# A change to a kernel

A Trainium2 kernel in Tile for eight cores. Each change is traced through the code before it is run; then its result is given, and at the end why.

## The inputs

From the reference program:

~~~python
D_MODEL = 1024
BATCH = 1
SEQ = 256
DEPTH = 2
N_MIXERS = 2
N_NSA_LAYERS = (DEPTH + 1) // 2
N_HG_LAYERS = DEPTH // 2
EPS = 1e-6
ROPE_THETA = 10000.0
NSA_HEADS = 16
NSA_KV_GROUPS = 4
NSA_HPG = NSA_HEADS // NSA_KV_GROUPS
NSA_HEAD_DIM = D_MODEL // NSA_HEADS
NSA_Q_W = NSA_HEADS * NSA_HEAD_DIM
NSA_KV_W = NSA_KV_GROUPS * NSA_HEAD_DIM
NSA_IN = 2 * NSA_Q_W + 6 * NSA_KV_W + 3 * NSA_HEADS
CMP_BLOCK = 32
CMP_STRIDE = 16
CMP_HIDDEN = 4 * NSA_HEAD_DIM
SEL_BLOCK = 64
SEL_TOPK = 16
WINDOW = 512
NSA_QBLOCK = 128
HG_EXPAND = 128
HG_HEADS = D_MODEL // HG_EXPAND
HG_KDIM = HG_EXPAND
HG_VDIM = D_MODEL // HG_HEADS
HG_K_W = HG_HEADS * HG_KDIM
HG_V_W = HG_HEADS * HG_VDIM
HG_IN = 2 * HG_K_W + 2 * HG_V_W
HG_CHUNK = 64
kernel_name = "nsa_hgrn2_interleaved_hybrid"
_drawn_inputs = setup_float32
def setup_float32(seed: int = 0) -> dict:
    key = jax.random.key(0)
    ks = jax.random.split(key, 16)
    nrm = lambda k, shape: jax.random.normal(k, shape, jnp.float32)
    w = lambda k, shape, fan_in: nrm(k, shape) * fan_in ** -0.5
    hd = NSA_HEAD_DIM
    return {
        "x": nrm(ks[0], (BATCH, SEQ, D_MODEL)),
        "norm_w": 1.0 + 0.01 * nrm(ks[1], (DEPTH, D_MODEL)),
        "nsa_w_in": w(ks[2], (N_NSA_LAYERS, D_MODEL, NSA_IN), D_MODEL),
        "nsa_pe_k": 0.02 * nrm(ks[3], (N_NSA_LAYERS, CMP_BLOCK, hd)),
        "nsa_pe_v": 0.02 * nrm(ks[4], (N_NSA_LAYERS, CMP_BLOCK, hd)),
        "nsa_wk1": w(ks[5], (N_NSA_LAYERS, CMP_BLOCK * hd, CMP_HIDDEN), CMP_BLOCK * hd),
        "nsa_wk2": w(ks[6], (N_NSA_LAYERS, CMP_HIDDEN, hd), CMP_HIDDEN),
        "nsa_wv1": w(ks[7], (N_NSA_LAYERS, CMP_BLOCK * hd, CMP_HIDDEN), CMP_BLOCK * hd),
        "nsa_wv2": w(ks[8], (N_NSA_LAYERS, CMP_HIDDEN, hd), CMP_HIDDEN),
        "nsa_w_out": w(ks[9], (N_NSA_LAYERS, NSA_Q_W, D_MODEL), NSA_Q_W),
        "hg_w_in": w(ks[10], (N_HG_LAYERS, D_MODEL, HG_IN), D_MODEL),
        "hg_lb_logits": 0.5 * nrm(ks[11], (DEPTH, HG_K_W)),
        "hg_norm": 1.0 + 0.01 * nrm(ks[12], (N_HG_LAYERS, HG_V_W)),
        "hg_w_out": w(ks[13], (N_HG_LAYERS, HG_V_W, D_MODEL), HG_V_W),
        "final_norm": 1.0 + 0.01 * nrm(ks[14], (D_MODEL,)),
    }
def setup_float32(seed=0):
    import zlib
    import numpy as np
    out = dict(_drawn_inputs(seed))
    spreads = {}
    factors = {'norm_w': 6.819,
     'nsa_pe_k': 8.0,
     'nsa_pe_v': 32.893,
     'hg_norm': 60.462,
     'final_norm': 33.144}
    for name, (base, spread) in spreads.items():
        noise = np.random.default_rng([zlib.crc32(name.encode()), seed]).standard_normal(out[name].shape)
        drawn = base * np.exp(spread * noise) if base else spread * noise
        out[name] = __import__('jax').numpy.asarray(drawn.astype(out[name].dtype))
    for name, factor in factors.items():
        out[name] = (out[name] * factor).astype(out[name].dtype)
    return out
def setup_inputs():
    return {k: jnp.asarray(v).astype(jnp.bfloat16) for k, v in setup_float32(0).items()}
~~~

## The kernel

This version passes the check below. Parts that the changes do not touch are left out, as marked.

~~~python
import numpy as np
import ml_dtypes
import concourse.bass as bass
from concourse import mybir
from concourse.masks import make_identity
from concourse.replica_groups import PhysicalAddress, get_dma_mask_from_physical, logical_to_physical_core_id
AF = mybir.ActivationFunctionType
ALU = mybir.AluOpType
AX = mybir.AxisListType
BF = mybir.dt.bfloat16
F32 = mybir.dt.float32
ET = mybir.EngineType
G8 = [list(range(8))]
NEG = -1.0e30
def input_shard_spec():
    return {}
def _consts():
    p = np.arange(128)
    c = {}
    ident = np.eye(128)
    causal = np.where(p[None, :] <= p[:, None], 0.0, NEG)
    pat = (p[:, None] % 32 == p[None, :] % 32) * 1.0
# ... lines 23 to 39 left out
    cc = np.tile(np.cos(angc), (4, 1)) * 0.125**0.5
    sc = np.concatenate([-np.sin(angc), np.sin(angc)] * 2, 0) * 0.125**0.5
    c["F"] = np.concatenate([rt.reshape(128, -1), cc, sc, (p[:, None] // 32 == np.arange(4)[None, :]) * 1.0], 1).astype(np.float32)
    sel = np.zeros((8, 128, 2, 32))
    for j in range(8):
# ... lines 45 to 48 left out
    c["S"] = sel.reshape(1024, 64).astype(ml_dtypes.bfloat16)
    sumsel = (p[:, None] % 16 == n[None, :]).astype(np.float32)
    vm = np.zeros((128, 2))
    for r in range(32):
        vm[r, r // 16] = 1.0
    M = np.zeros((2, 128, 8, 128))
    D = np.zeros((2, 128, 8, 128))
    for tau in range(2):
        for li in range(8):
            m = 128 >> li
            for a in range(128):
                g = 128 * tau + a
                blk = (g // (2 * m)) * 2 * m
                refi = blk + m - 1
                s = 128 * tau + p
                if g <= refi:
                    M[tau, :, li, a] = (s > g) & (s <= refi)
                    D[tau, a, li, a] = 1.0
                else:
                    M[tau, :, li, a] = (s > refi) & (s <= g)
    assert np.array_equal(M[0, :, 1:], M[1, :, 1:]) and np.array_equal(D[0, :, 1:], D[1, :, 1:])
    fm = np.zeros((128, 5, 32))
    for i, m in enumerate((8, 4, 2, 1)):
        s = p[:, None] % 32
        q = np.arange(32)[None, :]
        fm[:, i] = (s // (2 * m) == q // (2 * m)) & ((s // m) % 2 == 0) & ((q // m) % 2 == 1)
    fm[:, 4] = p[:, None] % 32 == np.arange(32)[None, :]
    bm = np.zeros((128, 4, 32))
    for j in range(4):
        bm[32 * j : 32 * j + 32, j] = 1.0
    c["H"] = np.concatenate([M[0].reshape(128, 1024), M[1][:, 0], fm.reshape(128, 160), bm.reshape(128, 128)], 1).astype(
        ml_dtypes.bfloat16
    )
    assert np.array_equal(D[0], ident[:, None, :] * (1 - M[0]))
    c["B"] = np.concatenate([sumsel, vm], 1).astype(ml_dtypes.bfloat16)
    return c
def kernel(tc, ins, outs):
    with tc.manual_schedule(engines={ET.PE, ET.SP, ET.Activation, ET.DVE}):
        _body(tc, ins, outs)
def _body(tc, ins, outs):
    nc = tc.nc
    C = _consts()
    dA = nc.inline_tensor(C["A"], name="cst_a")
    dF = nc.inline_tensor(C["F"], name="cst_f")
    dS = nc.inline_tensor(C["S"], name="cst_s")
    dH = nc.inline_tensor(C["H"], name="cst_h")
    dB = nc.inline_tensor(C["B"], name="cst_b")
    NF = C["F"].shape[1]
    NH = C["H"].shape[1]
    x = ins["x"]
    W = ins["nsa_w_in"]
    WH = ins["hg_w_in"]
    out = outs[0]
    sy = nc.sync
    act = nc.scalar
    dve = nc.vector
    pool = nc.gpsimd
    pe = nc.tensor
    pid = nc.sync.partition_id()
    grp = pid // 2
    with tc.sbuf_pool(name="sb", bufs=1) as sb, tc.tile_pool(name="ps", bufs=1, space=bass.MemoryType.PSUM) as ps:
        def T(name, shape, dt=BF):
            return sb.tile(list(shape), dt, name=name, tag=name)
        def P(bank, name, shape, dt=F32):
            return ps.tile(list(shape), dt, name=name, tag="bank" + bank)
        xn = T("xn", [128, 2, 1024])
        act.dma_start(out=xn[:, 0, :], in_=x[0, 0:128, :])
        cA = T("cA", [128, 448])
        vec = T("vec", [16, 128])
        act.dma_start(out=vec[:], in_=ins["norm_w"][:, :].rearrange("l (k p) -> (l k) p", p=128))
        ident = T("ident", [128, 128])
        make_identity(nc, ident[:])
        ident = ident[:]
        causal = cA[:, 128:256]
        act.dma_start(out=xn[:, 1, :], in_=x[0, 128:256, :])
        act.preload_act_table_set("natural_log_exp_and_others")
        Wk = W[0].rearrange("(k p) c -> p k c", p=128)
        wqk = T("wqk", [128, 8, 4, 64])
        selt = T("selt", [128, 2, 32])
        for kh in range(2):
            ks_ = slice(4 * kh, 4 * kh + 4)
            sy.dma_start(
                out=wqk[:, ks_, 0:2, :].rearrange("p k a c -> p k (a c)"), in_=Wk[:, ks_, bass.ds(pid * 128, 128)]
            )
            for b in range(2):
                sy.dma_start(out=wqk[:, ks_, 2 + b, :], in_=Wk[:, ks_, bass.ds(grp * 64 + 1536 + 512 * b, 64)])
            if kh == 0:
                sy.dma_start(out=selt[:].rearrange("p a b -> p (a b)"), in_=dS[bass.ds(pid * 128, 128), :])
        cF = T("cF", [128, NF], F32)
        rope = cF[:, 0:256].rearrange("p (t a d) -> p t a d", t=2, a=2)
        csc = cF[:, 256:288].rearrange("p (i n) -> p i n", i=2)
        rmask = cF[:, 288:292]
        wkc = T("wkc", [128, 8, 512])
        sy.dma_start(out=wkc[:, 0:4, :], in_=Wk[:, 0:4, 1024:1536])
        sy.dma_start(out=cF[:], in_=dF[:, :])
        sy.dma_start(out=wkc[:, 4:8, :], in_=Wk[:, 4:8, 1024:1536])
        pev = T("pev", [4, 128])
        for i, nm_ in enumerate(("nsa_pe_k", "nsa_pe_v")):
            sy.dma_start(
                out=pev[2 * i : 2 * i + 2, :],
                in_=ins[nm_][0].rearrange("c d -> (c d)").rearrange("(a r) -> a r", a=2)[:, bass.ds(pid * 128, 128)],
            )
        sy.dma_start(out=cA[:, 128:448], in_=dA[:, 128:448])
        cB = T("cB", [128, 18])
        sy.dma_start(out=cB[:], in_=dB[:, :])
        sumsel = cB[:, 0:16]
        w1 = T("w1", [128, 2, 2, 256])
        for kv, nm_ in enumerate(("nsa_wk1", "nsa_wv1")):
            sy.dma_start(
                out=w1[:, kv, :, :],
                in_=ins[nm_][0].rearrange("(a r) f -> r a f", a=2)[bass.ds(pid * 128, 128), :, :],
            )
        wvz = T("wvz", [128, 8, 262])
        sy.dma_start(out=wvz[:, :, 134:262], in_=Wk[:, :, bass.ds(pid * 128 + 2608, 128)])
        sy.dma_start(out=wvz[:, :, 128:134], in_=Wk[:, :, bass.ds(pid * 6 + 2560, 6)])
        w2 = T("w2", [128, 2, 2, 64])
        for kv, nm_ in enumerate(("nsa_wk2", "nsa_wv2")):
            sy.dma_start(out=w2[:, kv, :, :], in_=ins[nm_][0].rearrange("(a p) f -> p a f", p=128))
        for b in range(2):
            sy.dma_start(out=wvz[:, :, 64 * b : 64 * b + 64], in_=Wk[:, :, bass.ds(grp * 64 + 1792 + 512 * b, 64)])
        wo = T("wo", [128, 8, 1024])
        wov = ins["nsa_w_out"][0].rearrange("(k p) c -> p k c", p=128)
        def load_wo(k):
            return sy.dma_start(out=wo[:, k : k + 2, :], in_=wov[:, k : k + 2, :])
        xs = T("xs", [128, 256])
        for j in range(4):
            sy.dma_start(out=xs[32 * j : 32 * j + 32, :], in_=x[0, bass.ds(pid * 32, 32), 256 * j : 256 * j + 256])
        gated1 = load_wo(0)
        load_wo(2)
        lbl = T("lbl", [128, 2, 128])
        gnb = T("gnb", [128, 128])
        fnb = T("fnb", [128, 256])
        for l in range(2):
            sy.dma_start(out=lbl[:, l, :], in_=ins["hg_lb_logits"][l : l + 1, bass.ds(pid * 128, 128)].to_broadcast([128, 128]))
        lbc = T("lbc", [128, 2])
        for l in range(2):
            sy.dma_start(out=lbc[:, l : l + 1], in_=ins["hg_lb_logits"][l, bass.ds(pid * 128, 128)].unsqueeze(1))
        load_wo(4)
        load_wo(6)
        whg = T("whg", [128, 4, 8, 128])
        WHv = WH[0].rearrange("(k p) c -> p k c", p=128)
        def load_whg(i, off, k0=0, k1=8):
            return sy.dma_start(out=whg[:, i, k0:k1, :], in_=WHv[:, k0:k1, bass.ds(pid * 128 + off, 128)])
        cH = T("cH", [128, NH])
        Mx = cH[:, 0:1024].rearrange("p (l a) -> p l a", l=8)
        M1 = cH[:, 1024:1152]
        fmask = cH[:, 1152:1312].rearrange("p (l a) -> p l a", l=5)
        bmask = cH[:, 1312:1440].rearrange("p (j a) -> p j a", j=4)
        load_whg(0, 1024)
        gated2 = load_whg(1, 0)
        load_whg(3, 2048, 0, 4)
        gated3 = load_whg(3, 2048, 4, 8)
        sy.dma_start(out=cH[:], in_=dH[:, :])
        load_whg(2, 3072)
        sy.dma_start(out=gnb[:], in_=ins["hg_norm"][0:1, bass.ds(pid * 128, 128)].to_broadcast([128, 128]))
        wh = T("wh", [128, 8, 1024])
        whv = ins["hg_w_out"][0].rearrange("(k p) c -> p k c", p=128)
        gated4 = None
        for k in range(0, 8, 2):
            ld = sy.dma_start(out=wh[:, k : k + 2, :], in_=whv[:, k : k + 2, :])
            gated4 = gated4 or ld
        for j in range(4):
            sy.dma_start(
                out=fnb[32 * j : 32 * j + 32, :],
                in_=ins["final_norm"][256 * j : 256 * j + 256].unsqueeze(0).to_broadcast([32, 256]),
            )
        def gate(dma, inst):
            tc.add_manual_dep(
                dma.ins if hasattr(dma, "ins") else dma,
                (inst.ins if hasattr(inst, "ins") else inst).name,
                mybir.DependencyInfo(mybir.DependencyClass.Sync, mybir.DependencyReason.DATA),
                reason="load after the exchange",
            )
        zer = T("zer", [128, 512])
        dve.memset(zer[:], 0.0)
        oal = T("oal", [128, 8, 256])
        dve.memset(oal[:], 0.0)
        epsb = T("epsb", [128, 1], F32)
        pool.memset(epsb[:], 1e-6)
        vbd = T("vbd", [32, 2, 64])
        kbd = T("kbd", [128, 2, 2, 16], F32)
        pool.memset(kbd[:], 0.0)
        klr = T("klr", [128, 2, 2, 4, 2, 16])
        pool.memset(klr[:], 0.0)
        Dx = T("Dx", [128, 128])
        onef = T("onef", [128, 128])
        pool.memset(onef[:], 1.0)
        identf = T("identf", [128, 128], F32)
        pool.tensor_copy(identf[:], ident)
        pool.tensor_scalar(Dx[:], ident, -1.0, None, ALU.mult)
        def warm(n, w=512, bank="H"):
            wjunk = P(bank, "wjunk", [128, 512])
            for _ in range(n):
                pe.matmul(wjunk[:, 0:w], lhsT=zer[:, 0:128], rhs=zer[:, 0:w], start=True, stop=True)
        warm(6)
        xT = [P("ABEF"[i], f"xT{i}", [128, 2, 256], BF) for i in range(4)]
        hi = T("hi", [128, 8, 256])
        lo = T("lo", [128, 8, 256])
        vps = P("G", "vps", [128, 16], BF)
        vT = T("vT", [128, 16], F32)
        ss0 = T("ss0", [128, 2], F32)
        sq = T("sq", [128, 2, 1024])
        ms0 = T("ms0", [128, 2], F32)
        r0 = T("r0", [128, 2], F32)
        nr0 = T("nr0", [128, 2], F32)
        dve.scalar_tensor_tensor(sq[:, 0, :], xn[:, 0, :], 1.0, xn[:, 0, :], ALU.mult, ALU.mult, accum_out=ss0[:, 0:1])
        act.activation(sq[:, 1, :], xn[:, 1, :], AF.Square, accum_out=ss0[:, 1:2])
        for tau in range(2):
            if tau == 1:
                pe.transpose(vps[:], vec[:], ident[0:16, 0:16])
                dve.tensor_copy(vT[:], vps[:])
            for k in (0, 4, 1, 5, 2, 6, 3, 7):
                pe.transpose(xT[k % 4][:, k // 4, 128 * tau : 128 * tau + 128], xn[:, tau, 128 * k : 128 * k + 128], ident)
        qkp = [P("C", "qkp0", [128, 256]), P("D", "qkp1", [128, 256])]
        def qkproj(k):
            src = xT[k % 4][:, k // 4, :]
            act.activation(hi[:, k, :], src, AF.Copy, scale=vT[:, k : k + 1])
            dve.scalar_tensor_tensor(lo[:, k, :], src, vT[:, k : k + 1], hi[:, k, :], ALU.mult, ALU.subtract)
            qkmm(hi, k)
            if k:
                qkmm(lo, k - 1)
        def qkmm(h, k):
            for tau in range(2):
                pe.matmul(
                    qkp[tau][:],
                    lhsT=h[:, k, 128 * tau : 128 * tau + 128],
                    rhs=wqk[:, k, :, :].rearrange("p a c -> p (a c)"),
                    start=(k == 0 and h is hi),
                    stop=(k == 7 and h is lo),
                )
        selr = T("selr", [128, 2, 32])
        hs = T("hs", [128, 8, 32])
        peT = T("peT", [128, 4])
        rr = T("rr", [128, 2, 2, 64], F32)
        for k in range(3):
            qkproj(k)
        act.activation(ms0[:], ss0[:], AF.Ln, scale=1.0 / 1024, bias=epsb[:])
        act.activation(r0[:], ms0[:], AF.Exp, scale=-0.5)
        qkproj(3)
        act.activation(nr0[:], r0[:], AF.Copy, scale=-1.0)
        for tau in range(2):
            dve.tensor_scalar(selr[:, tau, :], selt[:, tau, :], r0[:, tau : tau + 1], None, ALU.mult)
        qkproj(4)
        hsp = P("G", "hsp", [128, 8, 32])
        for k in range(8):
            for tau in range(2):
                pe.matmul(hsp[:, k, :], lhsT=xn[:, tau, 128 * k : 128 * k + 128], rhs=selr[:, tau, :], start=tau == 0, stop=tau == 1)
        for k in range(5, 8):
            qkproj(k)
        qkmm(lo, 7)
        dve.tensor_tensor(hs[:], hsp[:], vT[:, 0:8].unsqueeze(2).to_broadcast([128, 8, 32]), ALU.mult)
        for tau in range(2):
            dve.tensor_scalar(
                rr[:, tau, :, :].rearrange("p a d -> p (a d)"),
                rope[:, tau, :, :].rearrange("p a d -> p (a d)"),
                r0[:, tau : tau + 1],
                None,
                ALU.mult,
            )
        r0d = T("r0d", [128, 2, 128])
        for tau in range(2):
            pool.tensor_scalar(r0d[:, tau, :], identf[:], r0[:, tau : tau + 1], None, ALU.mult)
        pvp = P("H", "pvp", [128, 4], BF)
        def pe_rows():
            pe.transpose(pvp[:], pev[:], ident[0:4, 0:4])
            return lambda: dve.tensor_copy(peT[:], pvp[:])
        qc = T("qc", [128, 2, 4, 64], F32)
        qs = T("qs", [128, 2, 4, 64], F32)
        qkd = T("qkd", [128, 2, 5, 64], F32)
        qkT = T("qkT", [128, 3, 2, 128], F32)
        def rotate(tau):
            src = qkp[tau][:].rearrange("p (a d) -> p a d", a=4)
            dve.tensor_tensor(qc[:, tau, :, :], src, rr[:, tau, 0, :].unsqueeze(1).to_broadcast([128, 4, 64]), ALU.mult)
            for hf in range(2):
                dve.tensor_tensor(
                    qs[:, tau, :, 32 * hf : 32 * hf + 32],
                    src[:, :, 32 - 32 * hf : 64 - 32 * hf],
                    rr[:, tau, 1, 32 * hf : 32 * hf + 32].unsqueeze(1).to_broadcast([128, 4, 32]),
                    ALU.mult,
                )
            dve.tensor_tensor(qkd[:, tau, 0:4], qc[:, tau], qs[:, tau], ALU.add)
            dve.tensor_tensor(qkd[:, tau, 4], qc[:, tau, 2], qs[:, tau, 2], ALU.add)
        def transp(tau):
            pT = P("AB"[tau], f"pT{tau}", [128, 3, 128])
            for i, a in enumerate((0, 2, 3)):
                pe.transpose(pT[:, i, :], qkd[:, tau, a : a + 2, :].rearrange("p a d -> p (a d)"), identf[:])
            act.activation(qkT[:, :, tau, :], pT[:], AF.Copy, scale=0.125**0.5)
        nm = T("nm", [128, 2, 2, 2], F32)
        ls = T("ls", [128, 2, 3, 2], F32)
        pr = T("pr", [128, 2, 2, 3, 128])
        sbk = {}
        def score_mm(tau, a):
            for b in range(2):
                for h in range(2):
                    hp = slice(64 * h, 64 * h + 64)
                    pe.matmul(
                        sbk[tau][h][:, b, 128 * a : 128 * a + 128],
                        lhsT=qkT[hp, 0, tau, :],
                        rhs=qkT[hp, 1 + (b ^ h), a, :],
                        start=False,
                        stop=True,
                        skip_group_check=True,
                    )
        def score_mask(tau):
            for h in range(2):
                pe.matmul(
                    sbk[tau][h][:, :, 128 * tau : 128 * tau + 128],
                    lhsT=ident,
                    rhs=causal.unsqueeze(1).to_broadcast([128, 2, 128]),
                    start=True,
                    stop=False,
                    skip_group_check=True,
                )
        def score_banks(tau):
            nk = 128 * (tau + 1)
            sbk[tau] = [P("CA"[tau], f"s{tau}0", [128, 2, nk]), P("ED"[tau], f"s{tau}1", [128, 2, nk])]
        def rowmax(tau, h):
            dve.tensor_reduce(nm[:, tau, h, :], sbk[tau][h][:], axis=AX.X, op=ALU.max, negate=True)
        def probs(tau, h):
            for b in range(2):
                dst = pr[:, b, h, 0, :] if tau == 0 else pr[:, b, h, 1:3, :].rearrange("p a k -> p (a k)")
                act.activation(
                    dst,
                    sbk[tau][h][:, b, :],
                    AF.Exp,
                    bias=nm[:, tau, h, b : b + 1],
                    accum_out=ls[:, tau, 1 + b, h : h + 1],
                )
        kcs = T("kcs", [128, 2, 2, 2, 16])
        h1s = T("h1s", [128, 512])
        h1r = T("h1r", [128, 512])
        def comp_kv():
            kcp = P("E", "kcp", [128, 2, 2, 2, 16])
            for kv in range(2):
                for gp in range(2):
                    for k in range(8):
                        pe.matmul(
                            kcp[:, kv, gp, :, :].rearrange("p a b -> p (a b)"),
                            lhsT=wkc[:, k, 256 * kv + 128 * gp : 256 * kv + 128 * gp + 128],
                            rhs=hs[:, k, :],
                            start=k == 0,
                            stop=k == 7,
                        )
            act.copy(kcs[:], kcp[:])
        def comp_rows():
            klr6 = klr[:].rearrange("p a v (gp g2) u b -> p a (v gp) g2 u b", g2=2)
            for par in range(2):
                for g2 in range(2):
                    for a in range(2):
                        src = kcs[64 * g2 : 64 * g2 + 64, :, :, par, a:16].rearrange("p v gp b -> p (v gp) b")
                        src = src.unsqueeze(2).to_broadcast([64, 4, 2, 16 - a])
                        dst = klr6[64 * par : 64 * par + 64, a, :, g2, :, 0 : 16 - a]
                        if g2 == 0:
                            dve.tensor_copy(dst, src)
                        elif par == 0:
                            act.copy(dst, src)
                        else:
                            pool.tensor_copy(dst, src)
        def comp_h1():
            h1p = P("G", "h1p", [128, 2, 256])
# ... lines 409 to 419 left out
            gate(gated1, act.copy(h1s[:], h1p[:].rearrange("p a b -> p (a b)")))
            with tc.collective(replica_groups=G8, shared_outs=[h1r[:]], sems=1) as cc:
                (recv,) = cc.sems
                inc = cc.remote_dma_broadcast_einops(h1r[:], h1s[:], remote_sem=recv, rearrange="R (S b) f -> S (R b) f")
                cc.wait_inc(recv, inc, acquire=[h1r[:]])
        vsb = T("vsb", [128, 2, 2, 64])
        eg = T("eg", [128, 2, 6], F32)
# ... lines 427 to 430 left out
        def r0_rows():
            rbp = P("F", "rbp", [128, 256])
            for tau in range(2):
                pe.matmul(rbp[:, 128 * tau : 128 * tau + 128], lhsT=onef[:], rhs=r0d[:, tau, :], start=True, stop=True)
            return lambda: act.copy(r0b[:], rbp[:])
        zTp = [None]
        def z_mm(kh):
            if kh == 0:
                zTp[0] = P("E", "zTp", [128, 256])
            for k in range(4 * kh, 4 * kh + 4):
                pe.matmul(zTp[0][:], lhsT=wvz[:, k, 134:262], rhs=hi[:, k, :], start=k == 0, stop=k == 7)
        def z_row():
            dve.tensor_tensor(zr[:], zTp[0][:], r0b[:], ALU.mult)
        def z_a():
            act.activation(ez[:], zr[:], AF.Exp, scale=-1.0)
        def z_b():
            dve.tensor_scalar(ez[:], ez[:], 1.0e17, 1.0, ALU.min, ALU.add)
        def z_c():
            act.activation(ez[:], ez[:], AF.Ln)
        def z_d():
            act.activation(ez[:], ez[:], AF.Exp, scale=-1.0)
        vp = [None, None]
        def v_mm(tau):
            vp[tau] = P("FB"[tau], f"v{tau}", [128, 134])
            for k in range(8):
                pe.matmul(
                    vp[tau][:],
                    lhsT=hi[:, k, 128 * tau : 128 * tau + 128],
                    rhs=wvz[:, k, 0:134],
                    start=k == 0,
                    stop=k == 7,
                )
        def v_out(tau):
            dve.tensor_scalar(
                vsb[:, tau, :, :].rearrange("p b d -> p (b d)"), vp[tau][:, 0:128], r0[:, tau : tau + 1], None, ALU.mult
            )
        def gate_exp(tau):
            act.activation(eg[:, tau, :], vp[tau][:, 128:134], AF.Exp, scale=nr0[:, tau : tau + 1])
        def gates_a():
            pool.tensor_scalar(eg[:], eg[:], 1.0e17, 1.0, ALU.min, ALU.add)
        ptt = T("ptt", [128, 12, 128])
        pt0 = ptt[:, 0:4, :]
        pt1 = ptt[:, 4:12, :]
        ptpa = [None]
        def ptrans0():
            ptpa[0] = P("C", "ptp0", [128, 8, 128], BF)
            for h in range(2):
                for b in range(2):
                    pe.transpose(ptpa[0][:, 2 * h + b, :], pr[:, b, h, 0, :], ident)
        def ptrans1(h):
            dst = ptpa[0][:, 4:8, :] if h == 0 else P("A", "ptp1", [128, 4, 128], BF)[:]
            for b in range(2):
                for a in range(2):
                    pe.transpose(dst[:, 2 * b + a, :], pr[:, b, h, 1 + a, :], ident)
            if h == 0:
                return lambda: dve.tensor_copy(ptt[:, 0:8, :], ptpa[0][:])
            return lambda: act.copy(ptt[:, 8:12, :], dst)
        w2d = T("w2d", [128, 2, 2, 2, 64])
        thh = T("thh", [128, 4, 16], F32)
# ... lines 490 to 495 left out
        def w2_dup():
            src = w2[:, 0, :, :].unsqueeze(2)
            dve.tensor_copy(w2d[:, :, 0, :, :], src.to_broadcast([128, 2, 2, 64]))
            for hf in range(2):
                dve.tensor_copy(
                    w2d[:, :, 1, :, 32 * hf : 32 * hf + 32],
                    src[:, :, :, 32 - 32 * hf : 64 - 32 * hf].to_broadcast([128, 2, 2, 32]),
                )
        h1Tp = [None]
        def cmp_h_mm():
            h1Tp[0] = h1T = P("G", "h1T", [128, 4, 16])
            for i in range(4):
                pe.matmul(h1T[:, i, :], lhsT=h1r[:, 128 * i : 128 * i + 128], rhs=sumsel, start=True, stop=True)
        def cmp_h_exp():
            act.activation(thh[:], h1Tp[0][:], AF.Exp, scale=-1.0)
        def cmp_h_clamp():
            dve.tensor_scalar(thh[:], thh[:], 1.0e17, 1.0, ALU.min, ALU.add)
        def cmp_h_ln():
            act.activation(thh[:], thh[:], AF.Ln)
        def cmp_h_sig():
            act.activation(thh[:], thh[:], AF.Exp, scale=-1.0)
        def cmp_h_mul():
            dve.tensor_tensor(hsi[:], thh[:], h1Tp[0][:], ALU.mult)
            for dup in range(2):
                pool.tensor_copy(hsd[:, :, dup, :], hsi[:, 2:4, :])
        kbs = T("kbs", [128, 2, 16], F32)
        def cmp_kv():
# ... lines 523 to 532 left out
            def rot():
                for h in range(2):
                    hp = slice(64 * h, 64 * h + 64)
                    dve.tensor_tensor(kbd[hp, :, h, :], cmp[hp], csc[hp], ALU.mult)
# ... lines 537 to 567 left out
            def soft_a():
                dve.tensor_reduce(mc[:], scp[:], axis=AX.X, op=ALU.max)
            def soft_b():
                dve.scalar_tensor_tensor(
                    scm[:].rearrange("p t h n -> p (t h) n"),
                    mc[:].rearrange("p t h -> p (t h)").unsqueeze(2).to_broadcast([128, 4, 16]),
                    -1.0e28,
                    scp[:].rearrange("p t h n -> p (t h) n"),
                    ALU.max,
                    ALU.subtract,
                )
            return soft_a, soft_b
        def cmp_exp():
            act.activation(pc[:], scm[:], AF.Exp, scale=-1.0)
        pcp = [None]
        def cmp_probs(copy):
            if copy:
                act.copy(pcT[:], pcp[0][:])
                return
            pcp[0] = P("H", "pcp", [32, 2, 128], BF)
            for tau in range(2):
                pe.transpose(pcp[0][:, tau, :], pc[:, tau, :, :].rearrange("p h n -> p (h n)"), ident)
        def cmp_sums():
            dve.tensor_reduce(ls[:, :, 0, :], pc[:], axis=AX.X, op=ALU.add)
# ... lines 592 to 595 left out
        def coef_mul():
            pool.tensor_tensor(cf[:, :, 1:3, :], ls[:, :, 1:3, :], egv[:, :, 1:3, :], ALU.mult)
        def coef_inv():
            dve.reciprocal(cf[:, :, 1:3, :], cf[:, :, 1:3, :])
        def coef_cmp_mul():
            dve.scalar_tensor_tensor(cf[:, :, 0, :], ls[:, :, 0, :], 1.0e-20, egv[:, :, 0, :], ALU.max, ALU.mult)
        def coef_cmp_inv():
            dve.reciprocal(cf[:, :, 0, :], cf[:, :, 0, :])
        def pv(tau):
            op_ = P("CF"[tau], f"op{tau}", [128, 2, 2, 64])
            for b in range(2):
                for h in range(2):
                    ap = op_[:, b, h, :]
                    if tau == 0:
                        pe.matmul(ap, lhsT=pt0[:, 2 * h + b, :], rhs=vsb[:, 0, b, :], start=True, stop=True, skip_group_check=True)
                    else:
                        for a in range(2):
                            pe.matmul(
# ... lines 614 to 633 left out
        def cmp_out():
            opc = P("D", "opc", [128, 2, 2, 64])
            for tau in range(2):
                pe.matmul(
                    opc[:, tau, :, :].rearrange("p h d -> p (h d)"), lhsT=pcT[:, tau, :], rhs=vbd[:].rearrange("p h d -> p (h d)"),
                    start=True, stop=True, skip_group_check=True,
                )
            return lambda: dve.tensor_tensor(og3[:, :, 0, :, :], opc[:], cf[:, :, 0, :].unsqueeze(3).to_broadcast([128, 2, 2, 64]), ALU.mult)
# ... lines 642 to 708 left out
        z_d()
        pool.tensor_tensor(szT[:], zr[:], ez[:], ALU.mult)
        coef_cmp_mul()
        cmp_probs(True)
# ... lines 713 to 720 left out
        ogr = T("ogr", [128, 8, 32])
        with tc.collective(replica_groups=G8, shared_outs=[ogr[:]], sems=1) as cc:
            (recv,) = cc.sems
            inc = cc.remote_dma_broadcast_einops(ogr[:], ogT[:], remote_sem=recv, rearrange="R p S t -> S p R t")
            cc.wait_inc(recv, inc, acquire=[ogr[:]])
        pat = T("pat", [128, 128], F32)
        act.copy(pat[:], cA[:, 256:384])
# ... lines 728 to 730 left out
        dve.tensor_tensor(dl[:], lbl[:, 0, :], lbl[:, 1, :], ALU.subtract)
        dve.tensor_scalar(dl[:], dl[:], 40.0, -40.0, ALU.min, ALU.max)
        act.activation(dle[:], dl[:], AF.Exp)
        act.activation(dle[:], dle[:], AF.Ln, bias=1.0)
# ... lines 735 to 738 left out
        dve.tensor_tensor(dcl[:], lbc[:, 0:1], lbc[:, 1:2], ALU.subtract)
        dve.tensor_scalar(dcl[:], dcl[:], 40.0, -40.0, ALU.min, ALU.max)
        act.activation(dce[:], dcl[:], AF.Exp, scale=-1.0)
        act.activation(dce[:], dce[:], AF.Ln, bias=1.0)
# ... lines 743 to 763 left out
        def row_ss(name, ys):
            junk = T("junk_" + name, [128, 2, 128], F32)
            ss = T("ss_" + name, [128, 2], F32)
            return ss, lambda hf: act.activation(junk[:, hf, :], ys[hf][:], AF.Square, accum_out=ss[:, hf : hf + 1])
        def row_rstd(name, bank, ss, n):
            sp = P(bank, "sp_" + name, [128, 1])
            for hf in range(2):
                pe.matmul(sp[:], lhsT=pat[:], rhs=ss[:, hf : hf + 1], start=hf == 0, stop=hf == 1)
            ln = T("ln_" + name, [128, 1], F32)
            act.activation(ln[:], sp[:], AF.Ln, scale=1.0 / n, bias=epsb[:])
            r = T("r_" + name, [128, 1], F32)
            return r, act.activation(r[:], ln[:], AF.Exp, scale=-0.5)
        y1 = out_proj("AC", "y1", ogr, wo, 4, [xs[:]])
        x1b = T("x1b", [128, 256])
        x1lo = T("x1lo", [128, 256])
        r1_ss, r1_sq = row_ss("r1", y1)
        h1Ts = T("h1Ts", [128, 2, 4, 32])
        g1 = vT[:, 8:16].rearrange("p (j c) -> p c j", c=2)
        hTp = [P("DE"[c2], f"hTp{c2}", [128, 128], BF) for c2 in range(2)]
        def h1_cols(c2):
            pe.transpose(hTp[c2][:], x1b[:, 128 * c2 : 128 * c2 + 128], ident)
            dve.tensor_tensor(
                h1Ts[:, c2],
                hTp[c2][:].rearrange("p (j t) -> p j t", j=4),
                g1[:, c2, :].unsqueeze(2).to_broadcast([128, 4, 32]),
                ALU.mult,
            )
# ... lines 791 to 795 left out
        r1_sq(1)
        r1, r1_i = row_rstd("r1", "G", r1_ss, 1024)
        hal = [T("hal0", [128, 8, 4, 32]), T("hal1", [128, 8, 4, 32])]
        rsl = T("rsl", [128, 8, 1], F32)
        gate(gated3, r1_i)
        with tc.collective(replica_groups=G8, shared_outs=[hal[0][:], hal[1][:], rsl[:]], sems=3) as cc:
            incs = []
            for c2 in range(2):
                incs.append(
                    cc.remote_dma_broadcast_einops(
                        hal[c2][:].rearrange("p r j t -> p r (j t)"),
                        h1Ts[:, c2].rearrange("p j t -> p (j t)"),
                        remote_sem=cc.sems[c2],
                        repeat="R p f -> S p R f",
                    )
                )
            incs.append(cc.remote_dma_broadcast_einops(rsl[:], r1[:], remote_sem=cc.sems[2], repeat="R p f -> S p R f"))
            for c2 in range(2):
                cc.wait_inc(cc.sems[c2], incs[c2], acquire=[hal[c2][:]])
            cc.wait_inc(cc.sems[2], incs[2], acquire=[rsl[:]])
        for c2 in range(2):
            cs = slice(128 * c2, 128 * c2 + 128)
# ... lines 818 to 846 left out
        for j in range(2, 4):
            act.copy(halT[:, 1, j], halv[1][:, j])
        def proj(dst, i, tau, j0=0, j1=4):
            for j in range(j0, j1):
                for c2 in range(2):
                    pe.matmul(
                        dst[:, tau, :],
                        lhsT=halT[:, c2, j, 4 * tau : 4 * tau + 4, :].rearrange("p r t -> p (r t)"),
                        rhs=whg[:, i, 2 * j + c2, :],
                        start=tau == 0 and c2 == 0 and j == 0,
                        stop=c2 == 1 and j == 3,
                        skip_group_check=True,
                    )
        for tau in range(2):
            proj(qp, 1, tau)
        for tau in range(2):
            proj(vp1, 3, tau, 0, 2)
        for tau in range(2):
            proj(vp1, 3, tau, 2, 4)
        ac = P("H", "ac", [128, 3, 128])
        pe.matmul(ac[:, 0:2, :], lhsT=zer[:, 0:128], rhs=zer[:, 0:256], start=True, stop=False, skip_group_check=True)
        fc = T("fc", [128, 2, 128], F32)
        fe = T("fe", [128, 2, 128], F32)
        fL = T("fL", [128, 2, 128], F32)
        t2 = T("t2", [128, 2, 128], F32)
        L2 = T("L2", [128, 2, 128], F32)
        lnk = T("lnk", [128, 2, 128])
        lgf = T("lgf", [128, 2, 128])
        qcl = T("qcl", [128, 2, 128], F32)
        qe = T("qe", [128, 2, 128], F32)
        qn = T("qn", [128, 2, 128])
        qsil = T("qsil", [128, 2, 128])
        nrs1 = T("nrs1", [128, 2], F32)
        pool.tensor_scalar(nrs1[:], rs1[:], -1.0, None, ALU.mult)
        ze = T("ze", [128, 2, 128], F32)
        szg = T("szg", [128, 2, 128])
        for tau in range(2):
            fcl = dve.tensor_scalar(fc[:, tau, :], fp[tau][:], rs1[:, tau : tau + 1], -40.0, ALU.mult, ALU.max)
            act.activation(fe[:, tau, :], fc[:, tau, :], AF.Exp, scale=-1.0)
        gate(gated4, fcl)
        for tau in range(2):
            dve.tensor_tensor(t2[:, tau, :], fe[:, tau, :], lb[:], ALU.mult)
        for tau in range(2):
            act.activation(fL[:, tau, :], fe[:, tau, :], AF.Ln, bias=1.0)
            act.activation(L2[:, tau, :], t2[:, tau, :], AF.Ln, bias=1.0)
            pool.tensor_tensor(lnk[:, tau, :], fc[:, tau, :], fL[:, tau, :], ALU.add)
        for tau in range(2):
            dve.tensor_scalar(qcl[:, tau, :], qp[:, tau, :], rs1[:, tau : tau + 1], -40.0, ALU.mult, ALU.max)
        for tau in range(2):
            dve.tensor_tensor(lgf[:, tau, :], L2[:, tau, :], fL[:, tau, :], ALU.subtract)
        for tau in range(2):
            act.activation(qe[:, tau, :], qcl[:, tau, :], AF.Exp, scale=-1.0)
        for tau in range(2):
            act.activation(qe[:, tau, :], qe[:, tau, :], AF.Ln, bias=1.0)
        for tau in range(2):
            act.activation(qe[:, tau, :], qe[:, tau, :], AF.Exp, scale=-1.0)
        E = T("E", [128, 2, 8, 128])
        Q = T("Q", [128, 2, 8, 128])
        Ed = T("Ed", [128, 2, 128])
        def exponents(half, tau):
            xp = P("EFAB"[2 * half + tau], f"xp{half}{tau}", [128, 4, 128])
            lv = slice(4 * half, 4 * half + 4)
            if tau == 1 and half == 0:
                pe.matmul(xp[:, 0, :], lhsT=lgf[:, 1, :], rhs=M1, start=True, stop=True, skip_group_check=True)
                pe.matmul(xp[:, 1:4, :], lhsT=lgf[:, 1, :], rhs=Mx[:, 1:4, :], start=True, stop=False, skip_group_check=True)
            else:
                pe.matmul(xp[:], lhsT=lgf[:, tau, :], rhs=Mx[:, lv, :], start=True, stop=False, skip_group_check=True)
            for li in range(4):
                m = 128 >> (4 * half + li)
                if m == 128:
                    if tau == 0:
                        pe.matmul(xp[:, li, :], lhsT=lnk[:, tau, :], rhs=Dx[:], start=False, stop=True, skip_group_check=True)
                    continue
                pe.matmul(
                    xp[:, li, :].rearrange("p (n two m) -> p n two m", two=2, m=m)[:, :, 0, :],
                    lhsT=lnk[:, tau, :],
                    rhs=Dx[:].rearrange("p (n two m) -> p n two m", two=2, m=m)[:, :, 0, :],
                    start=False,
                    stop=True,
                    skip_group_check=True,
                )
            act.activation(E[:, tau, lv, :], xp[:], AF.Exp)
        def queries(half, tau):
            lv = slice(4 * half, 4 * half + 4)
            dve.tensor_tensor(
                Q[:, tau, lv, :], E[:, tau, lv, :], qsil[:, tau, :].unsqueeze(1).to_broadcast([128, 4, 128]), ALU.mult
            )
        exponents(0, 0)
        exponents(0, 1)
        exponents(1, 0)
        qtp = P("C", "qtp", [128, 2, 128], BF)
        for tau in range(2):
            dve.tensor_tensor(qn[:, tau, :], qcl[:, tau, :], qe[:, tau, :], ALU.mult)
            pe.transpose(qtp[:, tau, :], qn[:, tau, :], ident)
        dve.tensor_scalar(qsil[:], qtp[:], omlb[:, 0:1], None, ALU.mult)
        exponents(1, 1)
        xd = P("C", "xd", [128, 2, 128])
        for tau in range(2):
            pe.matmul(xd[:, tau, :], lhsT=lnk[:, tau, :], rhs=Dx[:], start=True, stop=True)
        for tau in range(2):
            proj(zp, 2, tau)
        gz = T("gz", [128, 2, 128], F32)
        vh = T("vh", [128, 2, 128])
        act.activation(Ed[:], xd[:], AF.Exp)
        for tau in range(2):
            act.activation(vh[:, tau, :], vp1[:, tau, :], AF.Copy, scale=rs1[:, tau : tau + 1])
        for tau in range(2):
            act.activation(ze[:, tau, :], zp[:, tau, :], AF.Exp, scale=nrs1[:, tau : tau + 1])
        queries(0, 0)
        queries(0, 1)
        queries(1, 0)
        queries(1, 1)
        acs = T("acs", [128, 3, 128])
        pe.matmul(ac[:, 2, :], lhsT=E[:, 0, 0, :], rhs=Q[:, 1, 0, :], start=True, stop=True, skip_group_check=True)
        for li, m in ((1, 64), (2, 32), (3, 16)):
            for tau in range(2):
                for s0 in range(0, 128, 2 * m):
                    pe.matmul(
                        ac[s0 : s0 + m, tau, s0 + m : s0 + 2 * m],
                        lhsT=E[:, tau, li, s0 : s0 + m],
                        rhs=Q[:, tau, li, s0 + m : s0 + 2 * m],
                        start=False,
                        stop=True,
                        skip_group_check=True,
                    )
        act.copy(acs[:], ac[:])
        fms = T("fms", [128, 2, 5, 32])
        ssh = T("ssh", [128, 2], F32)
        lnh = T("lnh", [128, 2], F32)
        rsh = T("rsh", [128, 2], F32)
        hos = T("hos", [128, 2, 128], F32)
        o2 = T("o2", [128, 2, 128])
        o2T = T("o2T", [128, 8, 32])
        for tau in range(2):
            fi = P("FB"[tau], f"fi{tau}", [128, 5, 32])
            for i in range(5):
                for j in range(4):
                    w = slice(32 * j, 32 * j + 32)
                    if i < 4:
                        l, r = E[:, tau, 4 + i, w], Q[:, tau, 4 + i, w]
                    else:
                        l, r = Ed[:, tau, w], qsil[:, tau, w]
                    pe.matmul(fi[w, i, :], lhsT=l, rhs=r, start=True, stop=True, skip_group_check=True)
            dve.tensor_tensor(fms[:, tau], fi[:], fmask, ALU.mult)
        dve.tensor_scalar(ze[:], ze[:], 1.0e17, 1.0, ALU.min, ALU.add)
        act.activation(ze[:], ze[:], AF.Ln)
        act.activation(ze[:], ze[:], AF.Exp, scale=-1.0)
        for tau in range(2):
            dve.scalar_tensor_tensor(gz[:, tau, :], zp[:, tau, :], rs1[:, tau : tau + 1], gnb[:], ALU.mult, ALU.mult)
        dve.tensor_tensor(szg[:], gz[:], ze[:], ALU.mult)
        rsd = T("rsd", [128, 2, 128])
        ho = [P("A", "ho0", [128, 128]), P("C", "ho1", [128, 128])]
        for tau in range(2):
            for i in range(5):
                for j in range(4):
                    w = slice(32 * j, 32 * j + 32)
                    pe.matmul(
                        ho[tau][w, :], lhsT=fms[w, tau, i, :], rhs=vh[w, tau, :], start=i == 0, stop=False, skip_group_check=True
                    )
        for tau in range(2):
            if tau == 1:
                pe.matmul(ho[tau][:], lhsT=acs[:, 2, :], rhs=vh[:, 0, :], start=False, stop=False, skip_group_check=True)
            pe.matmul(ho[tau][:], lhsT=acs[:, tau, :], rhs=vh[:, tau, :], start=False, stop=True, skip_group_check=True)
            act.activation(hos[:, tau, :], ho[tau][:], AF.Square, accum_out=ssh[:, tau : tau + 1])
            dve.tensor_tensor(o2[:, tau, :], ho[tau][:], szg[:, tau, :], ALU.mult)
        act.activation(lnh[:], ssh[:], AF.Ln, scale=1.0 / 128, bias=epsb[:])
        act.activation(rsh[:], lnh[:], AF.Exp, scale=-0.5)
        dve.tensor_scalar(rsd[:, 0, :], ident, rsh[:, 0:1], None, ALU.mult)
        act.activation(rsd[:, 1, :], ident, AF.Copy, scale=rsh[:, 1:2])
        warm(4)
        for tau in range(2):
            o2p = P("BE"[tau], f"o2p{tau}", [128, 128])
            pe.matmul(o2p[:], lhsT=o2[:, tau, :], rhs=rsd[:, tau, :], start=True, stop=True)
            (dve.tensor_copy if tau == 0 else act.copy)(o2T[:, 4 * tau : 4 * tau + 4, :].rearrange("p a b -> p (a b)"), o2p[:])
        o2r = T("o2r", [128, 8, 32])
        with tc.collective(replica_groups=G8, shared_outs=[o2r[:]], sems=1) as cc:
            (recv,) = cc.sems
            inc = cc.remote_dma_broadcast_einops(o2r[:], o2T[:], remote_sem=recv, rearrange="R p S t -> S p R t")
            cc.wait_inc(recv, inc, acquire=[o2r[:]])
        x2 = out_proj("FA", "y2", o2r, wh, 5, [x1b[:], x1lo[:]])
        x2f = T("x2f", [128, 2, 128], F32)
        r2_ss, r2_sq = row_ss("r2", x2)
        for hf in range(2):
            r2_sq(hf)
            dve.tensor_tensor(x2f[:, hf, :], x2[hf][:], fnb[:, 128 * hf : 128 * hf + 128], ALU.mult)
        r2, _ = row_rstd("r2", "G", r2_ss, 1024)
        ob = T("ob", [128, 256])
        x2w = x2f[:].rearrange("p a c -> p (a c)")
        act.activation(ob[:, 176:256], x2w[:, 176:256], AF.Copy, scale=r2[:])
        dve.tensor_scalar(ob[:, 0:176], x2w[:, 0:176], r2[:], None, ALU.mult)
        parts = [oal[32 * j : 32 * j + 32] for j in range(4)]
        with tc.collective(replica_groups=G8, shared_outs=parts, sems=4) as cc:
            for arm in tc.SwitchCoreId([ET.Pool], n=256):
                rank = arm.logical % 8
                node = arm.node_id_4
                def phys(r):
                    return logical_to_physical_core_id(arm.logical - rank + r, node)
                root = PhysicalAddress.from_phys(phys(0), node_id=node)
                for j in range(4):
                    cc.remote_dma(
                        parts[j][:, rank, :],
                        ob[32 * j : 32 * j + 32, :],
                        remote_sem=cc.sems[j],
                        pid=root.pnc,
                        routing_id=root.rid,
                        dma_engine_mask=get_dma_mask_from_physical(arm.pa.phys, root.phys),
                    )
                if rank == 0:
                    total = sum(get_dma_mask_from_physical(phys(r), root.phys).bit_count() for r in range(8))
                    for j in range(4):
                        cc.wait_inc(cc.sems[j], total, acquire=[parts[j]])
        ov = out[0].rearrange("(r t) (j c) -> j t r c", t=32, c=256)
        for j in range(4):
            (act if j == 2 else sy).dma_start(out=ov[j], in_=oal[32 * j : 32 * j + 32, :, :])
~~~

## The check

Each version is built for the chip and then run in the instruction-level simulator with its race detector on. The run must end, and the outputs must be finite and agree with the reference within bounds. A version can fail by a data race, a semaphore race, a deadlock, NaN or inf, wrong values, a read of memory that it has not written, or a refusal by the build. The simulator fills memory that was never written with NaN and refuses most reads of bytes that still belong to an earlier tile. Tile gives a tile its slot at its first write; tiles of one tag take their slots in the order in which the code first writes them, while other ready work may be reordered; a deadlock over slots is found when the kernel is built.

## Change 1, to the kernel above

~~~diff
--- before.py
+++ after.py
@@ -222,6 +222,7 @@
         zer = T("zer", [128, 512])
         dve.memset(zer[:], 0.0)
         oal = T("oal", [128, 8, 256])
+        oal2 = T("oal2", [32, 8, 512])
         dve.memset(oal[:], 0.0)
         epsb = T("epsb", [128, 1], F32)
         pool.memset(epsb[:], 1e-6)
@@ -1034,27 +1035,31 @@
         x2w = x2f[:].rearrange("p a c -> p (a c)")
         act.activation(ob[:, 176:256], x2w[:, 176:256], AF.Copy, scale=r2[:])
         dve.tensor_scalar(ob[:, 0:176], x2w[:, 0:176], r2[:], None, ALU.mult)
-        parts = [oal[32 * j : 32 * j + 32] for j in range(4)]
-        with tc.collective(replica_groups=G8, shared_outs=parts, sems=4) as cc:
+        parts = [oal[0:32], oal[32:64], oal2[:]]
+        with tc.collective(replica_groups=G8, shared_outs=parts, sems=3) as cc:
+            pool.memset(o2T[0:1, 0, 0:1], 0.0)
+            pool.memset(r1[0:1, :], 0.0)
             for arm in tc.SwitchCoreId([ET.Pool], n=256):
                 rank = arm.logical % 8
                 node = arm.node_id_4
                 def phys(r):
                     return logical_to_physical_core_id(arm.logical - rank + r, node)
                 root = PhysicalAddress.from_phys(phys(0), node_id=node)
+                dst = [oal[0:32, rank, :], oal[32:64, rank, :], oal2[:, rank, 0:256], oal2[:, rank, 256:512]]
                 for j in range(4):
                     cc.remote_dma(
-                        parts[j][:, rank, :],
+                        dst[j],
                         ob[32 * j : 32 * j + 32, :],
-                        remote_sem=cc.sems[j],
+                        remote_sem=cc.sems[min(j, 2)],
                         pid=root.pnc,
                         routing_id=root.rid,
                         dma_engine_mask=get_dma_mask_from_physical(arm.pa.phys, root.phys),
                     )
                 if rank == 0:
                     total = sum(get_dma_mask_from_physical(phys(r), root.phys).bit_count() for r in range(8))
-                    for j in range(4):
-                        cc.wait_inc(cc.sems[j], total, acquire=[parts[j]])
-        ov = out[0].rearrange("(r t) (j c) -> j t r c", t=32, c=256)
-        for j in range(4):
-            (act if j == 2 else sy).dma_start(out=ov[j], in_=oal[32 * j : 32 * j + 32, :, :])
+                    for j in range(3):
+                        cc.wait_inc(cc.sems[j], total * (1 + j // 2), acquire=[parts[j]])
+        ov = out[0].rearrange("(r t) c -> t r c", t=32)
+        for j in range(2):
+            sy.dma_start(out=ov[:, :, 256 * j : 256 * j + 256], in_=parts[j])
+        sy.dma_start(out=ov[:, :, 512:1024], in_=oal2[:])
~~~

### Trace

1. The diff, in order.
   - Hunk 1 adds `oal2 = T("oal2", [32, 8, 512])`, bf16, with its own tag, between `oal` and `dve.memset(oal[:], 0.0)`. That memset line is unchanged.
   - Hunk 2a: `parts` becomes `oal[0:32]`, `oal[32:64]`, `oal2[:]`, and `sems` goes from 4 to 3.
   - Hunk 2b: two Pool memsets are added, on `o2T[0:1, 0, 0:1]` and `r1[0:1, :]`.
   - Hunk 2c: the destination list `dst` is new. Sends 2 and 3 go to the two halves of `oal2[:, rank, :]`, and the semaphore index is `min(j, 2)`.
   - Hunk 2d: there are three waits, with threshold `total * (1 + j // 2)`.
   - Hunk 2e: the output leaves in three DMAs, all on `sy`. The view is `"(r t) c -> t r c"`.

2. Space for `oal2`. One row is 8·512·2 = 8192 bytes, reserved on every partition. The large printed tiles are `wo` and `wh` at 16384 each; `wkc` and `whg` at 8192; `xn`, `wqk`, `wvz`, `hi`, `lo`, `sq`, `oal`, `E` and `Q` at about 4096 each. They sum to about 86 KB. The remaining printed tiles are mostly 3 KB or less, so the printed total stays far from the roughly 208 KiB usable. Some allocations are not printed, so no exact total can be formed.

3. Shapes of the sends. The source `ob[32*j : 32*j+32, :]` is [32, 256].
   - j=0: `oal[0:32, rank, :]` is [32, 256].
   - j=1: `oal[32:64, rank, :]` is [32, 256].
   - j=2: `oal2[:, rank, 0:256]` is [32, 256].
   - j=3: `oal2[:, rank, 256:512]` is [32, 256].
   
   For j=2 the source partitions are 64–95 and the destination partitions 0–31. A DMA addresses its two sides separately, so this is an ordinary copy. Each dim 0 steps one row and the last dim is contiguous. For rank 7, j=3 the elements are 7·512+256 to 7·512+511 = 4095, the end of the 4096-element row. The sends are in bounds and do not overlap.

4. Can the shared semaphore be satisfied too early? `total` is the sum of the engine-mask bit counts over the eight senders for one column block.
   - `cc.sems[0]` gets block 0 and waits for total·(1+0) = total.
   - `cc.sems[1]` gets block 1 and waits for total·(1+0) = total.
   - `cc.sems[2]` gets blocks 2 and 3 and waits for total·(1+1) = 2·total.
   
   The Trainium skill's DMA page warns that two DMAs in flight on one semaphore can fill each other's count when a wait asks for part of it. Here the only wait on semaphore 2 asks for the whole sum of all sixteen sends, so no subset reaches it. Nothing reads `oal2` on the root at an intermediate value.

5. Do the two added memsets race with sends still reading those tiles? `o2T` is the source of the `o2r` broadcast, and `r1` of the `rsl` broadcast. A `wait_inc` on the receiving side does not by itself show that this core's outgoing reads have ended. However, both sends name the tile as an operand and the memset is a traced write to the same tile. That makes it a write-after-read dependency, for which Tile inserts the wait. Pool may write SBUF, and [1, 1] writes in bf16 and fp32 are legal. The printed code has no later reader of either tile: `o2r` was received earlier, `rsl` holds the broadcast copy, and `r1` appears in no line after its collective. Lines 818 to 846 lie before the memset, so any reader there is also tracked. The memsets lose no value that is still needed.

6. The output view. `out[0]` is [256, 1024], and `"(r t) c -> t r c"` with t=32 gives [32, 8, 1024].
   - j=0 writes columns 0:256 from `parts[0]`, [32, 8, 256].
   - j=1 writes columns 256:512 from `oal[32:64]`, [32, 8, 256].
   - The last DMA writes columns 512:1024 from `oal2`, [32, 8, 512].
   
   The old form sent `oal[32*j + t, r, c]` to row 32r+t, column 256j+c. The new one does the same: block 2 sits in `oal2` columns 0:256 (output 512:768) and block 3 in 256:512 (output 768:1024). On the root the mapping is right. Moving the j=2 store from `act` to `sy` removes no printed wait, since the dependency follows the tile.

7. Who writes `oal2` before the final read, core by core? On rank 0, all eight cores send into it through `pid=root.pnc`, and the waits under `if rank == 0` acquire it. Rows 0–31, r = 0..7 and all 512 columns are covered.
   
   On rank 1 the arm issues four sends, each addressed to `root = ... phys(0)`. None targets rank 1's own memory, and no other core's send does either. Ranks 2 to 7 are the same.

8. Is there a local write on those cores? `dve.memset(oal[:], 0.0)` names `oal` only. It covers all 128 partitions of `oal`, including 64–127, which are no longer used, but it does not reach `oal2`. No other printed line writes `oal2`. Being in `shared_outs` declares it a destination of the collective; the printed lines give no store of values by that declaration. Received tiles such as `ogr` and `o2r` also have no memset, but there every core receives a broadcast, so the comparison does not cover this gather-to-root pattern.

9. Is `oal2` read on ranks 1 to 7? `sy.dma_start(out=ov[:, :, 512:1024], in_=oal2[:])` stands outside both the switch and the `if rank == 0`. It therefore runs on every core. In the old code the corresponding store on ranks 1 to 7 sent the memset's zeros. In the new code it sends bytes that nobody wrote. The tag `oal2` has one tile, so by tag no earlier tile's data sits there; the simulator's fill for such memory is NaN. Columns 512:1024 of all 256 rows of `out` become NaN on seven cores, while columns 0:512 stay zero.

10. Would that be noticed? The old result on those cores was zero, so agreement is evidently judged on the root or on a combination of the cores; the printed lines do not say which. A sum would turn NaN, and a finiteness test on every core's output would also catch it. Only a harness that looks at the root alone would miss it.

11. Weighing. Semaphore counts, send shapes, the memsets and the root's mapping all close. The uninitialised `oal2` on ranks 1 to 7 remains, and it is read on every schedule. A copying DMA carries the NaN fill into the output, so NaN in an output is the expected first failure, ahead of an explicit refusal of the unwritten read. The residual chance of a pass is that only the root's output counts.

Verdict before the run: it produces NaN or inf (chance of passing: 23 in 100).

### Result

The version read memory that it had not written, or went out of bounds.

~~~text
concourse.bass_interp.WorkerFailure: Worker process crashed during simulation: 2 (exit code 1), 3 (exit code 1), 4 (exit code 1), 5 (exit code 1), 6 (exit code 1)
Worker 2 raised RuntimeError: Attempt to read data for sbuf tensor oal2_186 (id: 30) accessed memory that's uninitialized
(The other workers' errors are in this exception's `raised`, and on stderr.)
~~~

## Trying a fix

Step 9 found this. Workers 2 to 6 crashed; worker 2's message names `oal2_186` (id 30), the tile behind the unconditional `in_=oal2[:]` store. Only the root receives into it, so a zero fill beside that of `oal` must supply bytes elsewhere.

~~~diff
--- before.py
+++ after.py
@@ -225,4 +225,5 @@
         oal2 = T("oal2", [32, 8, 512])
         dve.memset(oal[:], 0.0)
+        dve.memset(oal2[:], 0.0)
         epsb = T("epsb", [128, 1], F32)
         pool.memset(epsb[:], 1e-6)
~~~

The memset covers all 32 partitions and 4096 elements that the last store reads, and it precedes the collective that lists `oal2[:]` in `shared_outs`, as for `oal`. It adds no space and changes no count. The residual risk is a fault that the crash hid, most likely around the two Pool memsets of `o2T` and `r1` inside the collective, whose earlier sends must have been read out. Chance of passing: 85 in 100.

The patched version passed the check.

The run confirms that zeroing `oal2` locally ends the refusal, and that no further fault shows in the simulator; the patched version was not run on a chip. The patch cures the fault: ranks 1 to 7 store defined zeros again. It gives up no part of the change and adds one early vector-engine write. The same memset issued from `pool` beside it would write the same bytes. The shared semaphore and the two Pool memsets ran only together, so neither is proven alone.

## Why change 1 failed

The rule comes from the checker and is confirmed by the message: a `dma_start` read of SBUF bytes that were never written is refused.

The `wait_inc` under `if rank == 0` supplies no bytes on the other cores. It declares a count, and the join pads the other arms up to the largest total.

In the passing kernel all four column blocks lay in `oal`, so its memset supplied zeros on the non-root cores.

On a chip (not run) the root's result would be whole, while the other cores would store whatever SBUF held. The printed code does not settle whether anyone uses those outputs.

The trace in hindsight. The cause was right, but the form of the failure was not. The deciding steps that hold are 7 and 8, with step 9's finding that the store runs on every core.

Step 9, "Columns 512:1024 of all 256 rows of `out` become NaN on seven cores", is false: the read itself was refused, so none of those unwritten bytes reached `out`.

Step 10, "Only a harness that looks at the root alone would miss it", is false: the refusal comes at the read, before any comparison. For the same reason its "A sum would turn NaN" describes a step that the run never reached.

Step 11, "ahead of an explicit refusal of the unwritten read", is false: the refusal came first. So are its "A copying DMA carries the NaN fill into the output", since the DMA's read was refused, and "The residual chance of a pass is that only the root's output counts", since the refusal ends the run whichever outputs are compared.

The patched version keeps the shared semaphore and the two Pool memsets and passes, which settles those doubts for the simulator only.

To carry over. When a gather to one root core moves part of its result into a new tile, check that the tile is initialised on the cores that receive nothing if the store after the switch runs on all of them. More generally, every SBUF byte that a core's `dma_start` reads must have been written on that core, by a local write or by a receive. Here the simulator refused the read before any NaN could reach the output.
